# A change to a kernel

A Trainium2 kernel in raw Bass. Each change is traced through the code before it is run; then its result is given, and at the end why.

## The inputs

From the reference program:

~~~python
D_MODEL = 1024
BATCH = 1
SEQ = 512
DEPTH = 1
CONV_WIDTH = D_MODEL
CONV_SIZE = 31
SSM_WIDTH = D_MODEL // 2
SSM_GROUP = 16
SSM_GROUPS = SSM_WIDTH // SSM_GROUP
SSM_STATE = 64
DT_MIN = 0.001
DT_MAX = 0.1
RMS_EPS = 1e-6
LN_EPS = 1e-5
IN_SPLITS = (2 * CONV_WIDTH, CONV_WIDTH, SSM_WIDTH, SSM_WIDTH, D_MODEL, D_MODEL)
IN_WIDTH = sum(IN_SPLITS)
IN_OFFSETS = [int(v) for v in np.cumsum(IN_SPLITS)[:-1]]
DEPTH_2 = 2
N_EVEN = (DEPTH_2 + 1) // 2
N_ODD = DEPTH_2 // 2
NORM_EPS = 1e-6
D_FF = 2816
CONV_WIDTH_2 = D_MODEL // 2
CONV_GROUPS = 8
CONV_TAPS = 3
RWKV_WIDTH = D_MODEL - CONV_WIDTH_2
RWKV_HEAD = 64
RWKV_HEADS = RWKV_WIDTH // RWKV_HEAD
DECAY_RANK = 32
ICLR_RANK = 32
GATE_RANK = 96
RWKV_GN_EPS = 64e-5
RWKV_SHIFT_COLS = 3 * RWKV_WIDTH + DECAY_RANK + ICLR_RANK + GATE_RANK
EVEN_IN = 3 * CONV_WIDTH_2 + RWKV_SHIFT_COLS
MLA_HEADS = 8
Q_RANK = 384
KV_RANK = 256
NOPE_DIM = 128
ROPE_DIM = 64
V_DIM = 128
QK_DIM = NOPE_DIM + ROPE_DIM
ROPE_THETA = 10000.0
def setup_inputs(seed=0):
    out = dict(first_inputs(seed))
    for name, value in second_inputs(seed + 1).items():
        if name != "x":
            out[name + "_2"] = value
    return out
def setup_inputs(seed=0):
    import zlib
    import numpy as np
    out = dict(_drawn_inputs(seed))
    spreads = {}
    factors = {'conv_ln_bias': 3.199,
     'ssm_lambda_re': 8.0,
     'ssm_b_re': 2.859,
     'ssm_b_im': 2.893,
     'ssm_c_re': 2.885,
     'ssm_c_im': 2.822,
     'b_ssm_glu': 8.0,
     'rwkv_w_up_2': 4.399,
     'rwkv_a0_2': 5.451,
     'rwkv_k_k_2': 5.859,
     'rwkv_k_a_2': 8.0,
     'rwkv_ln_w_2': 8.0,
     'rwkv_ln_b_2': 8.0,
     'mla_q_a_norm_2': 8.0,
     'mla_kv_a_norm_2': 8.0,
     'mla_q_norm_2': 8.0,
     'mla_k_norm_2': 8.0}
    for name, (base, spread) in spreads.items():
        noise = np.random.default_rng([zlib.crc32(name.encode()), seed]).standard_normal(out[name].shape)
        drawn = base * np.exp(spread * noise) if base else spread * noise
        out[name] = __import__('jax').numpy.asarray(drawn.astype(out[name].dtype))
    for name, factor in factors.items():
        out[name] = (out[name] * factor).astype(out[name].dtype)
    return out
~~~

## The kernel

This version passes the check below. Parts that the changes do not touch are left out, as marked.

~~~python
import math
from contextlib import ExitStack, contextmanager
import numpy as np
import concourse.bass as bass
from concourse import mybir
F32 = mybir.dt.float32
F32R = mybir.dt.float32r
I32 = mybir.dt.int32
ALU = mybir.AluOpType
ACT = mybir.ActivationFunctionType
AX = mybir.AxisListType.X
P = 128
T = 512
# ... lines 14 to 21 left out
CHUNK = 64
NCH = T // CHUNK
# ... lines 24 to 46 left out
def build(nc, IN, const_small, const_mask, OUT):
    ctx = ExitStack()
    with ctx:
# ... lines 50 to 54 left out
            def put(self, name, shape, dt=F32):
                t = nc.alloc_sbuf_tensor_at(name, shape, dt, offset=self.at)
                n = 4
                for s in shape[1:]:
                    n *= s
                self.at += (n + 63) // 64 * 64
                assert self.at <= end0, (name, self.at, end0)
                return t
# ... lines 63 to 65 left out
        def sem(name):
            return ctx.enter_context(nc.semaphore(name))
# ... lines 68 to 88 left out
        banks = ctx.enter_context(nc.psum_tensor("bank", [P, 8, T], F32))
        bank = [banks[:, i, :] for i in range(8)]
        dve_step, act_step, pool_step = sem("dve_step"), sem("act_step"), sem("pool_step")
        dve_sent, act_sent, pool_sent = Sent(), Sent(), Sent()
# ... lines 93 to 388 left out
        PRODUCT = {"P1": (0, "A11", 0), "P2": (1, "A12", 1), "P6": (2, "N2", 0), "P5": (3, "S1", 2), "P7": (4, "S3", 0),
# ... lines 390 to 392 left out
        PART_OF = (0, 0, 1, 1, 1, 2, 2)
# ... lines 394 to 407 left out
        def part_no(n, part):
            return counted(n, 2, 3) + part + 1
# ... lines 410 to 415 left out
        def part_used(n, blocks):
            if plain(n):
                return all_done(n) + (1 if blocks == (0, 2) else 2)
            return max(product_no(n, name) for name, (block, _, _) in PRODUCT.items() if blocks[0] <= block < blocks[1])
# ... lines 420 to 461 left out
        def gu_hi(act, n, part):
            v = in_half(n)
            b0, b1 = parts(n)[part]
            if part == 0 or plain(n):
                act.wait_ge(gu_in[v % 3], LOADED[n])
            else:
                act.wait_ge(gu_sum, sum_done(n, 1 + part))
# ... lines 469 to 474 left out
        def gu_lo(v_, n, part):
            v = in_half(n)
            b0, b1 = parts(n)[part]
            if not plain(n):
                v_.wait_ge(gu_sum, sum_done(n, 3))
            v_.wait_ge(gu_hi_ready, part_no(n, part))
# ... lines 481 to 515 left out
        def ffn_sp(sp, e):
            for c in range(2):
                n0 = GU_UNITS * e + GU * c
                U = U_F[e] + FFN_HALF * c
# ... lines 520 to 529 left out
        def ffn_pool(pool, e):
# ... lines 531 to 539 left out
            for c in range(2):
                n0 = GU_UNITS * e + GU * c
                U = U_F[e] + FFN_HALF * c
# ... lines 543 to 550 left out
        def ffn_act(act, e):
            s = nc.scalar
            def copy(n, name):
                b_ = gu_bank(n, 2 if name == "p5" else 0)
                act.wait_ge(gu_done, product_no(n, COPY_AFTER[name]))
                if name == "g2":
                    act.wait_ge(act_ready, ACT0 + n)
                    s.activation(gate_t[:, HT:T], b_[:, 0:HT], ACT.Identity).then_inc(gu_copied, 1)
# ... lines 559 to 564 left out
                s.activation(gu_copy_to(n, name), b_[:, 0:HT], ACT.Identity).then_inc(gu_copied, 1)
# ... lines 566 to 588 left out
            for c in range(2):
                n0 = GU_UNITS * e + GU * c
                U = U_F[e] + FFN_HALF * c
# ... lines 592 to 686 left out
        def ffn_dve(v, e):
# ... lines 688 to 723 left out
            for c in range(2):
                n0 = GU_UNITS * e + GU * c
                U = U_F[e] + FFN_HALF * c
# ... lines 727 to 801 left out
                for j in range(DT):
                    if j:
                        x_tile(j - 1)
                    b_ = bank_of(U + 2 * j)[:, :]
                    v.wait_ge(unit_done, U + 2 * j + 2)
                    V.tensor_tensor(b_, b_, R[:, :], ALU.mult).then_inc(dve_step, 1)
                    v.wait_ge(dve_step, dve_sent(dve_step))
                    V.scalar_tensor_tensor(xT[:, j, :], b_, 0.5, xT[:, j, :], ALU.mult, ALU.add).then_inc(group_read, 1)
                    v.wait_ge(group_read, dve_sent(group_read))
                    if c == 0 or e == 1:
# ... lines 812 to 815 left out
                        elif j == 4:
                            for part in range(1, len(parts(n0 + GU))):
                                gu_lo(v, n0 + GU, part)
# ... lines 819 to 824 left out
        def gu_product(pe, n, name, first, last=True):
            block, operand, which = PRODUCT[name]
            part = PART_OF[block]
# ... lines 828 to 830 left out
            sums = 8 * e + (4 if operand == "S3" else 0) if first and operand[0] != "A" else None
            pe.wait_ge(gu_hi_ready, part_no(n, part))
            def high(k):
                if sums is not None:
                    pe.wait_ge(st_hi_ready, sums + k + 1)
                nc.tensor.matmul(out, H[:, block, k, :], state_hi_lo(operand, k)[0], start=name in OPENS and k == 0, stop=False,
                                 skip_group_check=True)
            def low(k):
                if sums is not None:
                    pe.wait_ge(*(turned_lo_wait if operand == "S3" else state_lo_wait)(e, k))
                nc.tensor.matmul(out, H[:, block, k, :], state_hi_lo(operand, k)[1], start=False, stop=False, skip_group_check=True)
# ... lines 842 to 850 left out
            pe.wait_ge(gu_lo_ready, part_no(n, part))
            for k in range(4):
                ins = nc.tensor.matmul(out, L[:, block, k, :], state_hi_lo(operand, k)[0], start=False, stop=k == 3, skip_group_check=True)
# ... lines 854 to 921 left out
        def ffn_pe(pe, e):
            norm_at[e] = norm_no["pe"]
            for c in range(2):
                n0 = GU_UNITS * e + GU * c
                U = U_F[e] + FFN_HALF * c
# ... lines 927 to 948 left out
                last = n0 + 9
                pe.wait_ge(gu_copied, copy_no(last, "g2"))
                pe.wait_ge(gu_gate, GATE0 + counted(last + 1, 0, 1))
                pe.wait_ge(gu_up, counted(last + 1, 0, 2))
# ... lines 953 to 1054 left out
        def b3(x, shape):
            return x.unsqueeze(2).to_broadcast(shape)
# ... lines 1057 to 1117 left out
        def first_pool(pool):
# ... lines 1119 to 1121 left out
            for t_ in (Bblk[0], Bblk[1], CT[0], CT[1]):
                last = g.memset(t_[:, :, :, :], 0.0)
            last.then_inc(zeroed, 1)
            pool.wait_ge(zeroed, pool_sent(zeroed))
            def phases(i):
                p_ = i % 3
                pool.wait_ge(mats_ready, 2)
                g.tensor_tensor(ph_sin[p_][:, :], tidx[:, :], phase[:, i:i + 1].to_broadcast([P, T]), ALU.mult).then_inc(ph_ready, 1)
            def turn_back(i, part):
                c_, s_ = cosT[i % 3][:, :], sinT[i % 3][:, :]
                zr, zi = z_re[i % 2][:, :], z_im[i % 2][:, :]
                if part == 0:
# ... lines 1134 to 1187 left out
        def first_act(act):
# ... lines 1189 to 1215 left out
            def tables(i):
# ... lines 1217 to 1219 left out
                turned = act_sent(act_step)
                s.activation(sinT[p_][:, :], ph_sin[p_][:, :], ACT.Sin, scale=TURN_TO_RAD / TURN).then_inc(tab_ready, 1)
                act.wait_ge(act_step, turned)
# ... lines 1223 to 1344 left out
        def first_dve(v):
# ... lines 1346 to 1364 left out
            dtb = dtr[0:PAIRS, 2:4].unsqueeze(2).to_broadcast([PAIRS, 2, STATE])
# ... lines 1366 to 1449 left out
            g_, b_ = COL["glu_b"], COL["glu_b"] + 4
            v.wait_ge(setup_ps, PAR23_PS)
            V.tensor_copy(par[:, pre_.stop:g_], bank[7][:, pre_.stop - 2 * P:g_ - 2 * P]).then_inc(setup_rd, 1)
            V.tensor_scalar(par[:, g_:b_], bank[7][:, g_ - 2 * P:b_ - 2 * P], 0.5, None, M).then_inc(setup_rd, 1)
            V.tensor_copy(par[:, b_:NPAR], bank[7][:, b_ - 2 * P:NPAR - 2 * P]).then_inc(setup_rd, 1)
# ... lines 1455 to 1483 left out
            def turn_in(i):
# ... lines 1485 to 1487 left out
                mag = sp_col[:, 0, i:i + 1].to_broadcast([P, T])
# ... lines 1489 to 1620 left out
        def first_pe(pe):
# ... lines 1622 to 1735 left out
            def group_sum(b_, j, src):
                r_ = slice(32 * (j % 4), 32 * (j % 4) + 32)
                return mm(bank[b_][r_, :], ones[:, 0:32], src, start=j < 4, stop=j >= DT - 4)
# ... lines 1739 to 1784 left out
                mm(bank[0][:, m_:m_ + 1], tmp[3][:, m_ * P:(m_ + 1) * P], ones[:, 0:1], start=True, stop=False)
                if m_ == 0:
                    pe.wait_ge(o_sq, DT)
                ins = mm(bank[0][:, m_:m_ + 1], tmp[7 % 3][:, m_ * P:(m_ + 1) * P], ones[:, 0:1], start=False, stop=True)
            ins.then_inc(ln_ps, 1)
            pe.wait_ge(o_sq, DT + 1)
            for m_ in range(TT):
                pe.wait_ge(ln_gated, DIAG + m_ + 1)
                mm(bank[7][:, m_ * P:(m_ + 1) * P], ones[:, :], tmp[4][:, m_ * P:(m_ + 1) * P], start=True, stop=True).then_inc(ln_ps, 1)
        a = Map(ARENA)
        yc = a.put("yc", [P, 4, T])
        rT = a.put("rT", [P, 4, T])
        kT_at = a.at
        kT = a.put("kT", [P, 4, T])
# ... lines 1799 to 1815 stand in the diff
        z25 = a.put("z25", [P, T])
        pad = a.put("pad", [P, T + 8])
        masks = a.put("masks", [P, 10, CHUNK])
        lora_g = a.put("lora_g", [P, T])
        a_w = a.put("a_w", [P, 4, T])
# ... lines 1821 to 1834 stand in the diff
        b = Map(prep2_at)
        q_ += [b.put(f"prep{k}", [P, T]) for k in range(16, 20)]
        mixH = Map(kT_at).put("mixH", [P, DT, T], F32R)
        mixL = Map(b_w_at).put("mixL", [P, DT, T], F32R)
        ld_mask, MASKS_LOADED = ld_ssm, 96 + 64
        rw = {nm: sem("rw_" + nm) for nm in (
            "shifted", "rk_w", "rate", "vt_ps", "vt_rd", "z_act", "lr_ps", "sig_act", "csum", "exp_act", "kk_dve", "kk_sq", "kk_ps", "kk_max",
            "kk_root", "prep", "bon_in", "bon_ps", "bon_out", "tr_ps", "tr_rd", "gr_ps", "gr_rd", "nt_rd", "hv_ps", "hv_rd",
            "dinit", "nl", "m1_ps", "m1_rd", "d_ps", "d_rd", "xz_ps", "x_rd", "z_rd", "ft_ps", "ft_rd",
            "e_rd", "pt_ps", "pt_rd", "q_ps", "q_rd", "ch_ps", "ch_rd", "yi_ps", "gn_dve",
            "gn_act", "gn_ps", "g_ps", "done", "seen")}
        E_LEVELS = 5
        def d_no(w, lv, e_):
            both = lv < E_LEVELS - 1
            return w * (4 * E_LEVELS - 2) + 4 * lv + (2 if both else 1) * e_
        def d_read(w, lv, kind, e_):
            both = lv < E_LEVELS - 1
            return w * (4 * E_LEVELS - 2) + 4 * lv + (2 if both and kind == "dt" else 0) + e_ + 1
        def dt_init(w, e_):
            return 4 * w + e_ + 1
        def d_init(w, e_):
            return 4 * w + 2 + e_ + 1
        GRAMS = ["nt", "nt2", "dm", "h", "rb", "rk"]
        OTHER_HALF = ("nt2", "dm")
        MASKED = ["dm", "h", "rb", "rk"]
        def gr_no(w, kind):
            return 6 * w + GRAMS.index(kind) + 1
# ... lines 1862 to 1868 stand in the diff
                return bank[6 + i]
            if w == 0 and name in ("nt", "rb"):
                return bank[4 + i]
            if name == "nt2":
                return bank[2 + i]
            return bank[i if name in ("nt", "b", "a") else 2 + i]
        def gn_bank(w, jj):
            return bank[(2 if w == 0 else 4) + jj]
        def gate_bank(w, jj):
            return bank[(2 if w == 0 else 6) + jj]
        def part(c):
            return slice(64 * c, 64 * c + 64)
        def mask_b(k):
            return masks[:, k:k + 1, :].to_broadcast([P, NCH, CHUNK])
        def m4(ap2):
            return ap2.rearrange("p (m c) -> p m c", m=4)
        def b8(ap2):
            return ap2.rearrange("p (g c) -> p g c", c=CHUNK)
        def jm(ap2):
            return ap2.rearrange("p (j m c) -> p j m c", j=2, c=CHUNK)
        def chunks_of(x, w, c):
            return x[:, 2 * w:2 * w + 2, :].rearrange("p j (m c t) -> p j m c t", c=2, t=CHUNK)[:, :, :, c, :]
        def chunk_at(x, jj, c):
            return x[:, c % 2, part(4 * jj + c // 2)]
        def chunk_half(x, jj, c, e_):
            return x[part(e_), c % 2, part(4 * jj + c // 2)]
# ... lines 1895 to 1900 left out
        def even_pool(pool):
# ... lines 1902 to 1908 left out
            for c in range(15):
                split_lo(pool, U_EC - 3 + c)
                if c >= 2 and c % 3 == 2 and c < 14:
# ... lines 1912 to 1916 left out
                    g.tensor_tensor(Q(9), rT[:, J, :], kT[:, J, :], ALU.mult).then_inc(pool_step, 1)
# ... lines 1918 to 1920 left out
                elif c >= 3 and c % 3 == 0:
# ... lines 1922 to 1924 left out
                    g.tensor_tensor(rT[:, J, :], rT[:, J, :], Q(3), ALU.mult).then_inc(rw["rk_w"], 1)
# ... lines 1926 to 1928 left out
            for w in range(2):
                for lv in range(E_LEVELS):
                    for jj in range(2):
                        if lv == 0:
                            pool.wait_ge(rw["nt_rd"], 2 * w + jj + 1)
                        n_ = 2 * E_LEVELS * w + 2 * lv + jj
                        if n_ >= 2:
                            pool.wait_ge(rw["m1_ps"], n_ - 1)
                        g.tensor_tensor(b8(Nl[:, jj, :]), b8(NT[:, jj, :]), mask_b(1 + lv), ALU.mult).then_inc(rw["nl"], 1)
            for u in range(U_EO + 2, U_F[1]):
                split_lo(pool, u)
        def even_act(act):
            s = nc.scalar
            act.wait_ge(unit_done, U_EI)
            act.dma_start(masks[:, :, :], const_mask[:, 0:10 * CHUNK].rearrange("p (k c) -> p k c", c=CHUNK)).then_inc(ld_mask, 16)
# ... lines 1944 to 1962 left out
            def values_out(J):
                act.wait_ge(rw["vt_ps"], J + 1)
                s.activation(v_tok[:, J, :], bank[7][:, :], ACT.Copy).then_inc(rw["vt_rd"], 1)
# ... lines 1966 to 1990 left out
            def operand_out(w, name):
                for jj in range(2):
                    src = op_bank(name, jj, w)[:, :]
                    if name == "nt2":
                        act.wait_ge(rw["gr_ps"], gr_no(w, "nt2"))
                        s.activation(NT[:, jj, :], src, ACT.Copy).then_inc(rw["nt_rd"], 1)
                    elif name == "hv":
                        act.wait_ge(rw["hv_ps"], 2 * w + jj + 1)
                        s.activation(hv[:, jj, :], src, ACT.Copy).then_inc(rw["hv_rd"], 1)
                    elif name in ("b", "k", "a"):
                        i = TURNS[w].index(name)
                        act.wait_ge(rw["tr_ps"], 6 * w + 2 * i + jj + 1)
                        s.activation({"b": b_tok, "k": k_tok, "a": a_tok}[name][:, jj, :], src, ACT.Copy).then_inc(rw["tr_rd"], 1)
            def mix_hi(j, src):
                s.activation(mixH[:, j, :], src, ACT.Identity).then_inc(h_hi2, 1)
            def group_squares(w):
                for jj in range(2):
                    act.wait_ge(rw["gn_dve"], 4 * w + jj + 1)
                    s.activation(tmp[1 + jj][:, :], rT[:, 2 * w + jj, :], ACT.Square).then_inc(rw["gn_act"], 1)
# ... lines 2010 to 2017 left out
            def group_gates(w):
                for jj in range(2):
                    act.wait_ge(rw["g_ps"], 2 * w + jj + 1)
                    s.activation(tmp[1 + jj][:, :], gate_bank(w, jj)[:, :], ACT.Copy).then_inc(rw["gn_act"], 1)
            def group_affine(w, jj):
                j = 2 * w + jj
                act.wait_ge(rw["gn_dve"], 4 * w + 2 + jj + 1)
                s.activation(rT[:, j, :], rT[:, j, :], ACT.Identity, scale=pc("ln_w", j), bias=pc("ln_b", j)).then_inc(rw["gn_act"], 1)
            for name in ("nt2", "b", "a"):
                operand_out(0, name)
            for w in range(2):
                for lv in range(E_LEVELS):
                    for jj in range(2):
                        n_ = 2 * E_LEVELS * w + 2 * lv + jj
                        act.wait_ge(rw["m1_ps"], n_ + 1)
                        s.activation(M1[:, jj, :], bank[jj][:, :], ACT.Copy).then_inc(rw["m1_rd"], 1)
                    if w == 0:
                        for name in LEVEL_FILL[lv]:
                            operand_out(0, name)
                        continue
                    if lv == 0:
                        group_squares(0)
                        act.wait_ge(rw["gr_ps"], gr_no(1, "rk"))
                        act.wait_ge(rw["tr_ps"], 12)
                    elif lv == 1:
                        group_logs(0)
                    elif lv == 2:
                        group_roots(0)
                    elif lv == 4:
                        group_gates(0)
                        for jj in range(2):
# ... lines 2049 to 2057 stand in the diff
                            operand_out(1, name)
            for j in range(2):
                act.wait_ge(rw["done"], j + 1)
                mix_hi(4 + j, rT[:, j, :])
            split_hi(act, U_EO + 2)
            group_squares(1)
            split_hi(act, U_EO + 3)
            group_logs(1)
            group_roots(1)
            group_gates(1)
            group_affine(1, 0)
            split_hi(act, U_EO + 4)
            group_affine(1, 1)
            act.wait_ge(rw["done"], 3)
            mix_hi(6, rT[:, 2, :])
            split_hi(act, U_EO + 5)
            act.wait_ge(rw["done"], 4)
            mix_hi(7, rT[:, 3, :])
# ... lines 2076 to 2088 left out
        def even_dve(v):
# ... lines 2090 to 2095 left out
            V.memset(tmp[5][:, :].rearrange("p (c t) -> p c t", t=CHUNK)[:, :, 0:1], 0.0).then_inc(dve_step, 1)
# ... lines 2097 to 2105 left out
            def shift_in(n_):
                dst = ((rT, kT, vT)[n_ // 4][:, n_ % 4, :] if n_ < 12 else (z24, z25)[n_ - 12][:, :])
# ... lines 2108 to 2120 left out
            for J in range(5):
# ... lines 2122 to 2163 left out
                if J < 4:
                    v.wait_ge(rw["exp_act"], 3 * J + 3)
                    V.tensor_copy(wend[:, J, :], Q(3).rearrange("p (c t) -> p c t", t=CHUNK)[:, :, CHUNK - 1]).then_inc(dve_step, 1)
# ... lines 2167 to 2170 left out
                    V.scalar_tensor_tensor(a_w[:, J, :], Q(6), -1.0, Q(5), M, M).then_inc(dve_step, 1)
# ... lines 2172 to 2179 left out
                    v.wait_ge(dve_step, dve_sent(dve_step))
                elif j < 0:
                    shift_in(11)
            def last_conv(n_):
                if n_ == 0:
                    V.tensor_tensor(pad[:, 2:2 + T], tmp[0][:, :], tmp[1][:, :], M).then_inc(dve_step, 1)
                elif n_ == 1:
                    V.tensor_scalar(tmp[2][:, :], pad[:, 0:T], pc("ecw", 3), None, M).then_inc(dve_step, 1)
                elif n_ == 2:
                    V.scalar_tensor_tensor(tmp[2][:, :], pad[:, 1:1 + T], pc("ecw", 7), tmp[2][:, :], M, A).then_inc(dve_step, 1)
                elif n_ == 3:
                    V.scalar_tensor_tensor(tmp[2][:, :], pad[:, 2:2 + T], pc("ecw", 11), tmp[2][:, :], M, A).then_inc(dve_step, 1)
                else:
                    V.tensor_tensor(yc[:, 3, :], tmp[2][:, :], tmp[3][:, :], M).then_inc(dve_step, 1)
# ... lines 2194 to 2199 stand in the diff
                V.tensor_tensor(b8(dst[:, jj, :]), b8(op_bank(name, jj, w)[:, :]), mask_b(k), M).then_inc(rw["gr_rd"], 1)
                v.wait_ge(rw["gr_rd"], dve_sent(rw["gr_rd"]))
            def inverse_start(w):
                for jj in range(2):
                    dt_ = b8(DTm[:, jj, :])
                    v.wait_ge(rw["gr_ps"], gr_no(w, "nt"))
                    V.tensor_tensor(dt_, b8(op_bank("nt", jj, w)[:, :]), mask_b(0), M).then_inc(dve_step, 1)
                    v.wait_ge(dve_step, dve_sent(dve_step))
                    V.tensor_tensor(dt_, dt_, eye_b, A).then_inc(rw["dinit"], 1)
                    dve_sent(rw["dinit"])
            def operand_out(w, name):
                if name == "nt":
                    inverse_start(w)
                for jj in range(2):
                    if name in MASKED:
                        masked_out(w, name, jj)
                    if name == "dm":
                        d_ = b8(Dm[:, jj, :])
                        V.tensor_tensor(d_, d_, eye_b, A).then_inc(rw["dinit"], 1)
                        v.wait_ge(rw["dinit"], dve_sent(rw["dinit"]))
            def group_center(w):
                for jj in range(2):
                    y_ = rT[:, 2 * w + jj, :]
# ... lines 2223 to 2225 left out
            def group_scale(w, jj):
                y_ = rT[:, 2 * w + jj, :]
# ... lines 2228 to 2230 left out
            def group_finish(w, jj):
                y_ = rT[:, 2 * w + jj, :]
# ... lines 2233 to 2239 left out
                V.tensor_tensor(mixL[:, j, :], src, mixH[:, j, :].bitcast(F32), S).then_inc(h_lo2, 1)
            for name in ("nt", "dm", "h", "rb"):
                operand_out(0, name)
            for w in range(2):
                J = lambda jj: 2 * w + jj
                if w:
                    group_center(0)
                for lv in range(E_LEVELS):
                    if lv < E_LEVELS - 1:
                        for jj in range(2):
                            v.wait_ge(rw["d_ps"], d_no(w, lv, jj) + 1)
                            V.tensor_tensor(Dm[:, jj, :], bank[4 + jj][:, :], Dm[:, jj, :], A).then_inc(rw["d_rd"], 1)
                            dve_sent(rw["d_rd"])
                    for jj in range(2):
# ... lines 2254 to 2260 stand in the diff
                    if w and lv < 4:
                        lo_out(lv, yc[:, lv, :])
# ... lines 2263 to 2288 stand in the diff
                        V.scalar_tensor_tensor(Sm[:, jj, part(c + 1)], bank[4 + jj][:, part(c)], wend[:, J(jj), c:c + 1],
                                               chunk_at(Qm, jj, c), M, A).then_inc(rw["ch_rd"], 1)
                        dve_sent(rw["ch_rd"])
                    if w == 0:
                        for name in OPERAND_FILL[c - 1]:
                            operand_out(1, name)
                    elif c == 1:
                        for j in range(2):
                            lo_out(4 + j, rT[:, j, :])
                for c in range(2):
                    v.wait_ge(rw["yi_ps"], 2 * w + c + 1)
                    V.tensor_copy(chunks_of(rT, w, c), jm(bank[6 + c][:, :])).then_inc(rw["e_rd"], 1)
                    v.wait_ge(rw["e_rd"], dve_sent(rw["e_rd"]))
            group_center(1)
            for jj in range(2):
                group_scale(1, jj)
            for jj in range(2):
                group_finish(1, jj)
                lo_out(6 + jj, rT[:, 2 + jj, :])
# ... lines 2308 to 2325 left out
        def even_pe(pe):
# ... lines 2327 to 2368 left out
            LEFT = {"nt": b_w, "nt2": b_w, "dm": a_w, "h": kT, "rb": b_w, "rk": kT}
            RIGHT = {"nt": a_w, "nt2": a_w, "dm": b_w, "h": a_w, "rb": rT, "rk": rT}
            def operand(w, name):
                for jj in range(2):
# ... lines 2373 to 2382 left out
                    elif name == "k":
                        pe.wait_ge(rw["gr_rd"], masked_no(w, "dm", jj))
# ... lines 2385 to 2390 left out
                    elif name == "hv":
                        if w == 0:
                            pe.wait_ge(rw["tr_rd"], 4 + jj + 1)
                        pe.wait_ge(rw["gr_rd"], masked_no(w, "h", jj))
                    elif name == "rb" and w == 0:
                        pe.wait_ge(rw["dinit"], dt_init(0, jj))
                    elif name == "rk" and w == 0:
                        pe.wait_ge(rw["hv_rd"], jj + 1)
                    elif name == "rb":
                        pe.wait_ge(rw["hv_rd"], 2 * w + jj + 1)
                    elif name == "rk":
                        pe.wait_ge(rw["gr_rd"], masked_no(w, "rb", jj))
                    if name in ("b", "k", "a"):
                        arr = {"b": b_w, "k": kT, "a": a_w}[name]
# ... lines 2405 to 2407 left out
                    elif name == "hv":
                        blocks(out, lambda c, g_: st(Hm, c, jj, g_), lambda c, g_: tk(v_tok, c, jj, g_, 2 * w), rw["hv_ps"])
                if name in GRAMS:
                    for J in range(2 * w, 2 * w + 2):
                        for m_ in range(TT):
                            for e_, c in ((0, 0), (1, 1), (0, 1), (1, 0)):
                                t_ = part(2 * m_ + c)
                                half = part(1 - c if name in OTHER_HALF else c)
                                ins = mm(op_bank(name, e_, w)[half, part(4 * (J % 2) + m_)], LEFT[name][part(e_), J, t_], RIGHT[name][part(e_), J, t_],
                                         start=True, stop=True)
                    ins.then_inc(rw["gr_ps"], 1)
            def st(x, c, e_, g_):
                return x[part(c), e_, part(g_)]
            def tk(x, c, e_, g_, first=0):
                return x[part(c), first + g_ // 4, part(2 * (g_ % 4) + e_)]
            def blocks(out, lhs, rhs, done):
                for g_ in range(NCH):
                    for c in range(2):
                        ins = mm(out[part(c), part(g_)], lhs(c, g_), rhs(c, g_), start=True, stop=True)
                ins.then_inc(done, 1)
            def inverse_sides(e_):
                for g_ in range(NCH):
                    for c in range(2):
                        ins = mm(bank[e_][part(c), part(g_)], st(Nl, 1 - c, e_, g_), st(Dm, 1 - c, e_, g_), start=True, stop=True)
                ins.then_inc(rw["m1_ps"], 1)
            def inverse_grow(e_, both):
                for g_ in range(NCH):
                    if both:
                        for c in range(2):
                            ins_d = mm(bank[4 + e_][part(1 - c), part(g_)], st(DTm, c, e_, g_), st(M1, c, e_, g_), start=True, stop=True)
                    for c in range(2):
                        ins = mm(bank[6 + e_][part(c), part(g_)], st(M1, c, e_, g_), st(DTm, c, e_, g_), start=True, stop=True)
# ... lines 2440 to 2442 left out
            def turned(first, pairs, done, stop=True):
                for g_ in range(NCH):
                    for n_, (lhs, rhs) in enumerate(pairs):
                        for c, e_ in ((0, 0), (1, 1), (0, 1), (1, 0)):
                            ins = mm(bank[first + c][part(e_), part(g_)], lhs(c, e_, g_), rhs(c, e_, g_),
                                     start=n_ == 0 and (stop or g_ == 0), stop=stop and n_ == len(pairs) - 1)
                ins.then_inc(done, 1)
            def group_means(w):
                for jj in range(2):
                    pe.wait_ge(rw["e_rd"], 2 * w + 2)
                    mm(gn_bank(w, jj)[:, :], bones[:, :], rT[:, 2 * w + jj, :], start=True, stop=True).then_inc(rw["gn_ps"], 1)
            def group_sums(w):
                for jj in range(2):
                    pe.wait_ge(rw["gn_act"], 10 * w + jj + 1)
                    mm(gn_bank(w, jj)[:, :], bones[:, :], tmp[1 + jj][:, :], start=True, stop=True).then_inc(rw["gn_ps"], 1)
            def group_gate(w):
                for jj in range(2):
                    if w == 0:
                        pe.wait_ge(rw["gn_act"], 2 + jj + 1)
                    c_ = slice(P * (2 * w + jj), P * (2 * w + jj) + P)
                    mm(gate_bank(w, jj)[:, :], lora_g[:, c_], z25[:, :], start=True, stop=True).then_inc(rw["g_ps"], 1)
# ... lines 2464 to 2469 stand in the diff
                    if first:
                        pe.wait_ge(rw["dinit"], d_init(w, e_))
                        pe.wait_ge(rw["tr_rd"], 6 * w + (4 if w else 2) + e_ + 1)
                    else:
                        pe.wait_ge(rw["d_rd"], w * (4 * E_LEVELS - 2) + 4 * (lv - 1) + e_ + 1)
                        if looped:
                            pe.sem_inc(rw["seen"])
                    inverse_sides(e_)
                if between:
                    between()
                for e_ in range(2):
                    pe.wait_ge(rw["m1_rd"], 2 * E_LEVELS * w + 2 * lv + e_ + 1)
                    if first:
                        pe.wait_ge(rw["dinit"], dt_init(w, e_))
                        if w:
                            pe.wait_ge(rw["e_rd"], e_ + 1)
                        else:
                            pe.wait_ge(rw["gr_rd"], masked_no(0, "rb", e_))
                    else:
                        pe.wait_ge(rw["d_rd"], w * (4 * E_LEVELS - 2) + 4 * (lv - 1) + 2 + e_ + 1)
                        if looped:
                            pe.sem_inc(rw["seen"])
# ... lines 2492 to 2500 stand in the diff
                with pe.Fori(1, FULL) as lv:
                    level(1, lv, looped=True)
                level(1, FULL, last=True, between=lambda: group_gate(0))
            for w in range(2):
                J = lambda jj: 2 * w + jj
                if w == 0:
                    levels_first_half()
# ... lines 2508 to 2523 stand in the diff
                vt = lambda c, e_, g_: tk(v_tok, c, e_, g_, 2 * w)
# ... lines 2525 to 2535 stand in the diff
                def from_state(c, jj):
                    for e_ in range(2):
                        ins = mm(bank[6 + c % 2][part(e_), part(4 * jj + c // 2)], state(c, jj, e_), a_w[part(e_), J(jj), part(c)],
                                 start=False, stop=c >= 6 and jj == 1)
                    return ins
                for c in range(1, 7):
                    for jj in range(2):
                        if c == 1:
                            pe.wait_ge(rw["pt_rd"], 2 * w + 2)
                            pe.wait_ge(rw["q_rd"], 2 * w + 1)
                        else:
                            pe.wait_ge(rw["ch_rd"], 12 * w + 2 * (c - 2) + jj + 1)
                        for e_ in range(2):
# ... lines 2549 to 2556 stand in the diff
                        ins.then_inc(rw["yi_ps"], 1)
                    if w == 0:
                        for name in OPERAND_FILL[c - 1]:
                            operand(1, name)
                for jj in range(2):
                    pe.wait_ge(rw["ch_rd"], 12 * w + 10 + jj + 1)
                    ins = from_state(7, jj)
                ins.then_inc(rw["yi_ps"], 1)
            unit(pe, U_EO, 6, mixH, mixL, stop=False, ready=(h_lo2, MIX0))
            group_means(1)
            unit(pe, U_EO + 1, 6, mixH, mixL, stop=False)
            group_sums(1)
            group_gate(1)
# ... lines 2570 to 2625 left out
        mla = {nm: sem("mla_" + nm) for nm in (
            "sel", "angle", "table", "c_sq", "c_ps", "c_root", "c_norm", "c_hi", "c_lo", "pe_gain",
            "side_ps", "side_rd", "sq", "ss_mm", "qs_rd", "qs_ps", "q_root", "k_root", "q_scale", "rk",
# ... lines 2629 to 2651 left out
        def odd_act(act):
            s = nc.scalar
            act.wait_ge(unit_done, U_OI)
            act.dma_start(pos_i[:, :], IN["positions_2"][0:1, :].to_broadcast([P, T])).then_inc(lsem, 16)
# ... lines 2656 to 2663 left out
            def c_root(g_, dst, dim):
                act.wait_ge(mla["c_ps"], g_ + 1)
                s.activation(dst[:, :], bank[5 - g_][:, :], ACT.Sqrt, scale=1.0 / dim, bias=EPS6).then_inc(mla["c_root"], 1)
# ... lines 2667 to 2688 left out
            for m_ in range(20):
# ... lines 2690 to 2701 left out
                elif m_ == 15:
                    act.wait_ge(mla["rope_t"], 4)
                    odd_tiles = qp[:, :, :].rearrange("p h (i two c) -> p h i two c", two=2, c=P)[:, :, :, 1, :]
# ... lines 2705 to 2721 left out
            for h in range(AH_):
                for part, (b_, lo_, hi_) in enumerate(((4, PTO[0], PTO[1]), (6, PTO[2], TRI[TT]))):
                    if part and h + 1 < AH_:
                        exps(h + 1, TILE_ORDER[:2])
                    act.wait_ge(mla["t_ps"], 3 * h + (1, 3)[part])
                    if h >= 2:
                        act.wait_ge(mla["o_ps"], h - 1)
                    s.activation(probT[h % 2][:, lo_:hi_], bank[b_][:, 0:hi_ - lo_], ACT.Copy).then_inc(mla["t_act"], 1)
# ... lines 2730 to 2748 left out
        def odd_dve(v):
# ... lines 2750 to 2761 left out
            V.tensor_copy(selp_f[:, 0:100:33], bones[:, 0:1].to_broadcast([P, 4])).then_inc(dve_step, 1)
            dve_sent(dve_step)
            V.tensor_copy(selp_f[:, 128:228:33], bones[:, 64:65].to_broadcast([P, 4])).then_inc(dve_step, 1)
            v.wait_ge(dve_step, dve_sent(dve_step))
            V.tensor_copy(sel_pe[:, 0:4], bones[:, 64:65].to_broadcast([P, 4])).then_inc(mla["sel"], 1)
# ... lines 2767 to 2771 left out
            def c_norm(g_, rr, js, gname):
                v.wait_ge(mla["c_root"], g_ + 1)
# ... lines 2774 to 2843 left out
            def k_scale(h):
                b_ = side_bank("key", h)
                v.wait_ge(mla["side_ps"], side_no("key", h))
                V.tensor_tensor(kp[:, h, :], b_[:, :], kdup[:, :], M).then_inc(dve_step, 1)
                dve_sent(dve_step)
                V.tensor_tensor(kn[:, h, :], b_[:, :], kn[:, h, :], M).then_inc(mla["side_rd"], 1)
                dve_sent(mla["side_rd"])
            for m_ in range(20):
# ... lines 2852 to 2865 left out
                if m_ == 9:
                    v.wait_ge(mla["k_root"], 1)
                    V.reciprocal(rk8[0:64, :], rk8[0:64, :]).then_inc(mla["rk"], 1)
                    dve_sent(mla["rk"])
# ... lines 2870 to 2939 left out
        def odd_pe(pe):
            mm, tr = nc.tensor.matmul, nc.tensor.transpose
            q = norm_no["pe"]
            def c_sum(g_, tiles, first):
                for n_, t_ in enumerate(tiles):
                    pe.wait_ge(mla["c_sq"], first + n_ + 1)
                    ins = mm(bank[5 - g_][:, :], ones[:, :], t_[:, :], start=n_ == 0, stop=n_ == len(tiles) - 1)
                ins.then_inc(mla["c_ps"], 1)
            def side(what, i):
# ... lines 2949 to 2962 left out
                else:
                    pe.wait_ge(mla["rk"], 1)
                    r_ = slice(32 * (i % 2), 32 * (i % 2) + 32)
                    col = 32 * (i % 2) + i // 2
                    ins = mm(out, ident[r_, col:col + 1].to_broadcast([32, P]), rk8[r_, :], start=True, stop=True)
                ins.then_inc(mla["side_ps"], 1)
            def head_sum(m_):
# ... lines 2970 to 2974 left out
                else:
                    b_, h = (bank[5], m_) if m_ < 8 else (bank[4], m_ - 12)
                    r_ = slice(32 * (h % 2), 32 * (h % 2) + 32)
                    ins = mm(b_[r_, :], sel[:, h // 2, :], s_, start=m_ < 2, stop=m_ >= 18)
# ... lines 2979 to 3060 left out
            for h in range(AH_):
# ... lines 3062 to 3072 left out
                for s_ in range(TT):
                    for i in range(s_, TT):
                        o_ = PTO[s_] + (i - s_) * P
                        b_ = (4, 5, 6, 6)[s_]
                        o_ -= PTO[min(s_, 2)]
                        ins = tr(bank[b_][:, o_:o_ + P], prob[h % 2][:, TRI[i] + s_ * P:TRI[i] + (s_ + 1) * P], ident[:, :])
# ... lines 3079 to 3179 left out
def constants():
# ... lines 3181 to 3183 left out
    blocks = (i[:, None] // 64 == i[None, :] // 64).astype(np.float32)
# ... lines 3185 to 3190 left out
    same = s // CHUNK == t // CHUNK
    masks = []
    for m_ in (1, 2, 4, 8, 16, 32):
        masks.append((s // (2 * m_) == t // (2 * m_)) & (s // m_ % 2 == 0) & (t // m_ % 2 == 1))
    masks.append(masks[0].T)
    masks.append(same & (s < t))
    masks.append(same & (s <= t))
    masks.append(i[:, None] == i[None, :])
    masks = [np.concatenate([x[0:64, 0:64], x[64:128, 64:128]]).astype(np.float32) for x in masks]
    masks.append(np.where(t <= s, 0.0, NEG).astype(np.float32))
    masks.append(np.eye(P, dtype=np.float32)[(i // 32 ^ 1) * 32 + i % 32])
    masks.append((s == 64 + t % 64).astype(np.float32))
    masks.append((s == 64 + (t % 64 + 32) % 64).astype(np.float32))
    return (np.ascontiguousarray(np.concatenate([eye, one, blocks, small], 1)),
            np.ascontiguousarray(np.concatenate(masks, 1)))
# ... lines 3206 to 3214 left out
def kernel(**inputs):
# ... lines 3216 to 3232 left out
    return r.results[0]["out"]
~~~

## The check

Each version is built for the chip and then run in the instruction-level simulator with its race detector on. The run must end, and the outputs must be finite and agree with the reference within bounds. A version can fail by a data race, a semaphore race, a deadlock, NaN or inf, wrong values, a read of memory that it has not written, or a refusal by the build. The simulator fills memory that was never written with NaN and refuses most reads of bytes that still belong to an earlier tile.

## Change 1, to the kernel above

~~~diff
--- before.py
+++ after.py
@@ -1799,17 +1799,17 @@
         prep_at = a.at
         NT = a.put("NT", [P, 2, T])
         DTm = a.put("DTm", [P, 2, T])
-        b_tok = a.put("b_tok", [P, 2, T])
+        Xm = a.put("Xm", [P, 2, T])
         k_tok = a.put("k_tok", [P, 2, T])
-        hv = a.put("hv", [P, 2, T])
+        Dm = a.put("Dm", [P, 2, T])
         PT = a.put("PT", [P, 2, T])
         Qm = a.put("Qm", [P, 2, T])
         Sm = a.put("Sm", [P, 2, T])
         b_w_at = a.at
         b_w = a.put("b_w", [P, 4, T])
         prep2_at = a.at
-        Dm = a.put("Dm", [P, 2, T])
-        a_tok = a.put("a_tok", [P, 2, T])
+        hv_a_tok = a.put("hv_a_tok", [P, 4, T])
+        hv, a_tok = hv_a_tok[:, 0:2, :], hv_a_tok[:, 2:4, :]
         vT = a.put("vT", [P, 4, T])
         z24 = a.put("z24", [P, T])
         lora = a.put("lora", [P, T])
@@ -1821,14 +1821,23 @@
         wend = a.put("wend", [P, 4, NCH])
         v_tok = a.put("v_tok", [P, 4, T])
         b = Map(hH_at)
-        Grb = b.put("Grb", [P, 2, T])
+        Grb_b_tok = b.put("Grb_b_tok", [P, 4, T])
+        Grb, b_tok = Grb_b_tok[:, 0:2, :], Grb_b_tok[:, 2:4, :]
         Grk = b.put("Grk", [P, 2, T])
         Nl = b.put("Nl", [P, 2, T])
         M1 = b.put("M1", [P, 2, T])
-        Xm = b.put("Xm", [P, 2, T])
         Zm = b.put("Zm", [P, 2, T])
         Hm = b.put("Hm", [P, 2, T])
         assert b.at <= ARENA
+        def st_and_tk(x, c, e_, g_):
+            i0, i1 = NCH * e_ + g_, 2 * NCH + NCH * (g_ // 4) + 2 * (g_ % 4) + e_
+            return x[part(c), :, :].rearrange("p a (n t) -> p (a n) t", t=CHUNK)[:, i0:i1 + 1:i1 - i0, :]
+        def two_results(rows, b_, g_):
+            return bank[b_ + g_ // 4][rows, :].rearrange("p (two m c) -> p two m c", two=2, c=CHUNK)[:, :, g_ % 4, :]
+        def results(b_, i):
+            return banks[:, b_:b_ + 2, 4 * CHUNK * i:4 * CHUNK * (i + 1)]
+        def halves(ap2):
+            return ap2.rearrange("p (j c) -> p j c", j=2)
         b = Map(prep_at)
         q_ = [b.put(f"prep{k}", [P, T]) for k in range(16)]
         assert b.at == b_w_at
@@ -1862,7 +1871,7 @@
         def masked_no(w, kind, i):
             return 8 * w + 2 * MASKED.index(kind) + i + 1
         OPERAND_FILL = [["nt", "nt2"], ["dm", "b"], ["k", "a"], ["h"], ["hv", "rb"], ["rk"]]
-        LEVEL_FILL = [["k", "hv"], [], [], [], ["rk"]]
+        LEVEL_FILL = [["k", "hv"], [], [], [], []]
         TURNS = [("b", "a", "k"), ("b", "k", "a")]
         def op_bank(name, i, w=0):
             if w == 0 and name in ("nt2", "h"):
@@ -2049,9 +2058,9 @@
                             group_affine(0, jj)
                     if lv < 4:
                         mix_hi(lv, yc[:, lv, :])
-                for jj in range(2):
-                    act.wait_ge(rw["xz_ps"], 4 * w + 2 + jj + 1)
-                    s.activation(Zm[:, jj, :], bank[2 + jj][:, :], ACT.Copy).then_inc(rw["z_rd"], 1)
+                act.wait_ge(rw["xz_ps"], 2 * w + 2)
+                s.activation(halves(Xm[:, 1, :]), results(2, 1), ACT.Copy).then_inc(rw["x_rd"], 1)
+                s.activation(halves(Zm[:, 1, :]), results(2, 0), ACT.Copy).then_inc(rw["z_rd"], 1)
                 if w == 0:
                     for names in OPERAND_FILL:
                         for name in names:
@@ -2194,6 +2203,7 @@
                 v.wait_ge(dve_step, dve_sent(dve_step))
             v.wait_ge(ld_mask, MASKS_LOADED)
             eye_b = mask_b(9)
+            eye_jm = masks[:, 9:10, :].unsqueeze(1).to_broadcast([P, 2, 4, CHUNK])
             def masked_out(w, name, jj):
                 dst, k = {"dm": (Dm, 6), "h": (Hm, 7), "rb": (Grb, 8), "rk": (Grk, 8)}[name]
                 v.wait_ge(rw["gr_ps"], gr_no(w, name))
@@ -2254,7 +2264,7 @@
                         v.wait_ge(rw["d_ps"], d_no(w, lv, jj) + (2 if lv < E_LEVELS - 1 else 1))
                         V.tensor_tensor(DTm[:, jj, :], bank[6 + jj][:, :], DTm[:, jj, :], A).then_inc(rw["d_rd"], 1)
                         v.wait_ge(rw["d_rd"], dve_sent(rw["d_rd"]))
-                    if w == 0 and lv == E_LEVELS - 1:
+                    if w == 0 and lv == 0:
                         operand_out(0, "rk")
                     if w == 0:
                         last_conv(lv)
@@ -2263,26 +2273,24 @@
                     if w and lv == 3:
                         for jj in range(2):
                             group_scale(0, jj)
-                for jj in range(2):
-                    v.wait_ge(rw["xz_ps"], 4 * w + jj + 1)
-                    V.tensor_copy(Xm[:, jj, :], bank[jj][:, :]).then_inc(rw["x_rd"], 1)
-                    dve_sent(rw["x_rd"])
+                v.wait_ge(rw["xz_ps"], 2 * w + 1)
+                V.tensor_copy(halves(Xm[:, 0, :]), results(0, 1)).then_inc(rw["x_rd"], 1)
+                V.tensor_copy(halves(Zm[:, 0, :]), results(0, 0)).then_inc(rw["z_rd"], 1)
                 if w:
                     for jj in range(2):
                         group_finish(0, jj)
                 v.wait_ge(rw["pt_ps"], w + 1)
                 for c in range(2):
-                    V.tensor_tensor(b8(PT[:, c, :]), b8(bank[4 + c][:, :]), eye_b, A).then_inc(rw["pt_rd"], 1)
+                    V.tensor_tensor(jm(PT[:, c, :]), results(4 + 2 * c, 1).rearrange("p j (m c) -> p j m c", c=CHUNK), eye_jm, A).then_inc(rw["pt_rd"], 1)
                     dve_sent(rw["pt_rd"])
+                for c in range(2):
+                    V.tensor_tensor(chunks_of(a_w, w, c), results(4 + 2 * c, 0).rearrange("p j (m c) -> p j m c", c=CHUNK), chunks_of(rT, w, c), A).then_inc(rw["ft_rd"], 1)
+                    v.wait_ge(rw["ft_rd"], dve_sent(rw["ft_rd"]))
                 v.wait_ge(rw["q_ps"], w + 1)
                 for c in range(2):
                     wend_b = wend[:, 2 * w:2 * w + 2, c::2].unsqueeze(3).to_broadcast([P, 2, 4, CHUNK])
                     V.tensor_tensor(jm(Qm[:, c, :]), jm(bank[c][:, :]), wend_b, M).then_inc(rw["q_rd"], 1)
                     v.wait_ge(rw["q_rd"], dve_sent(rw["q_rd"]))
-                v.wait_ge(rw["ft_ps"], 2 * w + 1)
-                for c in range(2):
-                    V.tensor_tensor(chunks_of(a_w, w, c), jm(bank[2 + c][:, :]), chunks_of(rT, w, c), A).then_inc(rw["ft_rd"], 1)
-                    v.wait_ge(rw["ft_rd"], dve_sent(rw["ft_rd"]))
                 for c in range(1, 7):
                     for jj in range(2):
                         v.wait_ge(rw["ch_ps"], 12 * w + 2 * (c - 1) + jj + 1)
@@ -2464,6 +2472,20 @@
             for name in ("nt", "nt2", "dm", "b", "a", "h", "rb"):
                 operand(0, name)
             FULL = E_LEVELS - 1
+            def blocks_of_two(e_):
+                for g_ in range(NCH):
+                    for c in range(2):
+                        ins = mm(two_results(part(c), 2 * e_, g_), st(DTm, c, e_, g_),
+                                 st_and_tk(hv_a_tok, c, e_, g_),
+                                 start=True, stop=True)
+                ins.then_inc(rw["xz_ps"], 1)
+            def turned_two():
+                for g_ in range(NCH):
+                    for c, e_ in ((0, 0), (1, 1), (0, 1), (1, 0)):
+                        ins = mm(two_results(part(e_), 4 + 2 * c, g_), st(Xm, c, e_, g_),
+                                 st_and_tk(Grb_b_tok, c, e_, g_),
+                                 start=True, stop=True)
+                ins.then_inc(rw["pt_ps"], 1)
             def level(w, lv, first=False, last=False, between=None, looped=False):
                 for e_ in range(2):
                     pe.wait_ge(rw["nl"], 2 * E_LEVELS * w + 2 * lv + e_ + 1)
@@ -2492,9 +2514,10 @@
                     inverse_grow(e_, not last)
             def levels_first_half():
                 level(0, 0, first=True, between=lambda: [operand(0, name) for name in LEVEL_FILL[0]])
+                operand(0, "rk")
                 with pe.Fori(1, FULL) as lv:
                     level(0, lv, looped=True)
-                level(0, FULL, last=True, between=lambda: operand(0, "rk"))
+                level(0, FULL, last=True)
             def levels_second_half():
                 level(1, 0, first=True, between=lambda: group_means(0))
                 group_sums(0)
@@ -2508,16 +2531,13 @@
                 else:
                     levels_second_half()
                 for e_ in range(2):
-                    pe.wait_ge(rw["d_rd"], d_read(w, E_LEVELS - 1, "dt", e_))
-                    blocks(bank[e_], lambda c, g_: st(DTm, c, e_, g_), lambda c, g_: tk(a_tok, c, e_, g_), rw["xz_ps"])
-                for e_ in range(2):
+                    pe.wait_ge(rw["d_rd"], d_read(w, E_LEVELS - 1, "dt", 1))
                     pe.wait_ge(rw["hv_rd"], 2 * w + e_ + 1)
                     if w:
                         pe.wait_ge(rw["gn_act"], 6 + e_ + 1)
                     else:
                         pe.wait_ge(rw["gr_rd"], masked_no(0, "rk", e_))
-                    blocks(bank[2 + e_], lambda c, g_: st(DTm, c, e_, g_), lambda c, g_: st(hv, c, e_, g_), rw["xz_ps"])
-                stX = lambda c, e_, g_: st(Xm, c, e_, g_)
+                    blocks_of_two(e_)
                 stZ = lambda c, e_, g_: st(Zm, c, e_, g_)
                 bt = lambda c, e_, g_: tk(b_tok, c, e_, g_)
                 kt = lambda c, e_, g_: tk(k_tok, c, e_, g_)
@@ -2525,11 +2545,12 @@
                 rb = lambda c, e_, g_: st(Grb, c, e_, g_)
                 rk = lambda c, e_, g_: st(Grk, c, e_, g_)
                 pe.wait_ge(rw["x_rd"], 2 * w + 2)
-                turned(4, [(stX, bt)], rw["pt_ps"])
+                pe.wait_ge(rw["gr_rd"], masked_no(w, "rb", 1))
+                turned_two()
                 pe.wait_ge(rw["z_rd"], 2 * w + 2)
                 turned(0, [(bt, stZ), (kt, vt)], rw["q_ps"])
                 pe.wait_ge(rw["gr_rd"], masked_no(w, "rk", 1))
-                turned(2, [(stX, rb)], rw["ft_ps"])
+                pe.wait_ge(rw["ft_rd"], 2 * w + 2)
                 turned(6, [(stZ, rb), (vt, rk)], rw["ft_ps"], stop=False)
                 def state(c, jj, e_):
                     return chunk_half(Qm, jj, 0, e_) if c == 1 else Sm[part(e_), jj, part(c)]
@@ -2549,8 +2570,7 @@
                             ins = mm(bank[4 + jj][part(e_), part(c)], chunk_half(PT, jj, c, e_), state(c, jj, e_), start=True, stop=True)
                         ins.then_inc(rw["ch_ps"], 1)
                     if c == 1:
-                        pe.wait_ge(rw["ft_rd"], 2 * w + 2)
-                        pe.wait_ge(rw["ft_ps"], 2 * w + 2)
+                        pe.wait_ge(rw["ft_ps"], w + 1)
                     for jj in range(2):
                         ins = from_state(c, jj)
                     if c == 6:
~~~

### Trace

1. Hunks in order.
- Layout: `Xm` takes the `b_tok` slot, `Dm` the `hv` slot; `hv` and `a_tok` become halves of `hv_a_tok` at `prep2_at`; `b_tok` joins `Grb` at `hH_at`, moving `Grk`, `Nl` and `M1`. Helpers `st_and_tk`, `two_results`, `results` and `halves` are added.
- `LEVEL_FILL[4]` loses `rk`.
- ACT copies X and Z for e=1 from banks 2-3; DVE copies X and Z for e=0 from banks 0-1.
- DVE: `eye_jm`; `rk` masked at level 0; PT and ft read from banks 4-7, with ft now before q.
- PE: `blocks_of_two`, `turned_two`, `rk` before the `Fori`; `xz_ps` 2 per w, `ft_ps` 1 per w; waits moved.

2. Space. In the arena, slots of equal size are exchanged: `NT` to `Sm` is still 16 T-rows, so `b.at == b_w_at` holds. `hv_a_tok` is 4 rows, as `Dm` plus `a_tok` were. At `hH_at`: 4+2+2+2+2+2 = 14 rows, as before. No growth.

3. Do the new aliases clobber live data? `mixL` starts at `b_w_at`, so rows 4-5 now lie on `hv`. `lo_out(4 + j, ...)` writes them at w=1, c==1, after DVE has waited for `ch_ps`; PE issued the last `hv` read, `blocks_of_two`, earlier, and matmuls complete in program order, as the Trainium skill's TensorE page states. Rows 6-7 fall on `a_tok` as before. `Dm` on prep8-9 is first written after `gr_ps` for "dm"; that is the same gate the old `Dm` had, and PE's bonus reads come before it on PE's queue if they use prep9. The exact `Q` map is left out. `M1` and `b_tok` at `hH_at` are written only after `m1_ps` and `tr_ps`, behind all earlier PE reads of that region.

4. Index check of `st_and_tk`. For e=0, g=0: i0=0, i1=16, step 16, two blocks. For e=1, g=3: i0=11, i1=16+6+1=23, step 12. For e=1, g=7: i0=15, i1=16+8+6+1=31, step 16. First block is `st`'s `[e, part(g)]`; second, in rows 2-3, is `tk`'s `[g//4, part(2*(g%4)+e)]`. `hv` and `Grb` are first halves, `a_tok` and `b_tok` second. The slices never reach step 0, and the end 32 is in bounds.

5. Output check. `two_results` for g=5 gives bank b_+1, columns 64-127 and 320-383: one bank per matmul, 128 columns. `results(b_, 0)` is the st product (Z, ft), `results(b_, 1)` the tk product (X, PT), with j = g//4. `halves(Xm[:, 0, :])` puts g=5 at 256+64, which is `part(5)`. Correct. For `jm(PT[:, c, :])`, j m c again gives g=4j+m; `eye_jm` repeats mask 9 over both. Each matmul has `start=True, stop=True`; it clears bits in its bank and quadrants but no data, so later columns do not damage earlier ones.

6. Legality. Vector inputs: one PSUM tensor each, three free dimensions at most ([2,4,64]). Reading two banks in one instruction is something the Trainium skill's advanced-details page allows. Writes go to SBUF fp32. Legal.

7. Semaphore counts. `xz_ps`: 2 per w; DVE waits 2w+1, ACT 2w+2. `x_rd`: one from DVE, one from ACT; PE waits 2w+2, which both must supply. Could w=1 increments meet the w=0 wait? They follow `xz_ps` of w=1, which PE issues after that wait. `z_rd` is the same. The dropped `dve_sent(rw["x_rd"])` has no printed consumer. `ft_ps`: 1 per w, waited at `w + 1`.

8. `blocks_of_two` operands. `d_read(..., 1)` covers both DTm halves; `hv_rd` 2w+e+1 covers `hv[:, e]`; `a_tok` was waited at the first level (`tr_rd` 4, then 12). Banks 2-3 are written only at e=1, after `masked_no(0, "rk", 1)` for w=0, or `gn_act` 8 for w=1. Banks 0-1 were emptied by `m1_rd`.

9. `turned_two` writes banks 4-7. The final DT read of 6-7 is under `d_rd`; `Dm` reads of 4-5 came earlier on DVE. `Xm` is under `x_rd`, `Grb` under the new `rb` wait, `b_tok` under the same `tr_rd`. Then `turned(0)` overwrites banks 0-1 after both `x_rd` and `z_rd`. `turned(6)` and `ch` follow `ft_rd`, which DVE signals after PT. `a_w` is ready before `from_state`.

10. Moved `rk`. PE waits `hv_rd` first, so banks 2-3 are drained; ACT does `hv` at lv 0 after `m1_ps`. DVE does `d_ps` for level 0, then `gr_ps` 6. PE's next wait on DVE, `d_rd` of level 0, precedes that. `gr_rd` order dm, h, rb, rk is kept. No cycle.

11. Cycle in the tail? PE: turned_two, turned(0), wait `ft_rd`. DVE: `pt_ps`, ft, then `q_ps`. `q_ps` is issued before PE waits for `ft_rd`. No cycle. At w=1, `group_finish` depends on ACT work placed before ACT's `xz_ps` wait.

12. What did the old order give away? Formerly ft followed q on DVE, so PE's `ft_rd` wait at c==1 implied `q_rd` 2w+2. Now it does not, while c==1 waits only `q_rd` 2w+1. `operand(1, "nt")` then writes banks 0 and 1, and DVE may still be reading `bank[1]` for `Qm[:, 1]`. A wait for "nt" would sit in the left-out lines at the head of `operand`; every printed branch there ("k", "hv", "rb", "rk") waits for its own bank's reader. The deciding line is not printed. `nt2` on banks 2-3 is safe through `x_rd` and `z_rd`. From c=2 on, `ch_rd` follows q on DVE.

13. Weighing: the operand pairing, banks and counts close. The riskiest new access is the four-bank write of `turned_two`, closed by the `d_rd` wait before and `ft_rd` after. The one remaining exposure is the bank 1 reuse by `nt`, a possible data race if no explicit `q_rd` wait is there; no printed line shows that fault. The forecast is a pass.

Verdict before the run: it passes the check (chance of passing: 77 in 100).

### Result

The version failed with a data race.

~~~text
PsumBankConflict: PSUM bank conflict (core 0): PE WRITE(bank) and the earlier DVE READ(bank) both use PSUM bank 1, partitions 64-95, and nothing orders them: the earlier instruction is DVE instruction #1019 and engine PE is only synchronized with DVE instructions through #1018.
Prior Instruction I-9043 : DVE TensorTensor wait:S[rw_q_rd]>=1 out=[dt.float32@Qm_152_set+512:[[1024, 128], [1, 512]]] in=[dt.float32@bank_set+512:[[4096, 128], [1, 512]], dt.float32@wend_164_set+1:[[32, 128], [2, 8], [0, 64]]] op=AluOpType.mult  update:S[rw_q_rd]++1
Current Instruction I-18944 :  PE Matmult out=[dt.float32@bank_set+262656:[[4096, 64], [1, 64]]] in=[dt.float32@a_w_163_set+132160:[[2048, 64], [1, 64]], dt.float32@b_w_154_set+132160:[[2048, 64], [1, 64]]] start_tensor_calc=True stop_tensor_calc=True tile_size=(64, 64) tile_position=(64, 64) 
~~~

## Trying a fix

Step 12 names this exposure. DVE #1019 is the read of `bank[1]` for `Qm[:, 1]`; PE knows DVE only through #1018 because it waits `q_rd` at `2 * w + 1`. The PE write, from `a_w` and `b_w`, is `operand(1, "nt")`. PE needs `q_rd` at `2 * w + 2` first.

~~~diff
--- before.py
+++ after.py
@@ -2571,4 +2571,5 @@
                         ins.then_inc(rw["ch_ps"], 1)
                     if c == 1:
+                        pe.wait_ge(rw["q_rd"], 2 * w + 2)
                         pe.wait_ge(rw["ft_ps"], w + 1)
                     for jj in range(2):
~~~

The new wait stands where the old `ft_rd` wait implied the same thing, before `operand(1, "nt")` and, at w=1, before `unit`. DVE signals both `q_rd` counts after `q_ps`, which PE has already issued, so no cycle arises. The counts are two per w, and nothing is allocated. The remaining risk is a second fault later in the run, in the w=1 half or the moved buffers, which the first conflict hid; the printed waits show none. Chance of passing: 84 in 100.

The patched version passed the check.

The run confirms the cause and the count: with `q_rd` at `2 * w + 2` the check passes; the patched version was not run on a chip. The patch cures the fault. It holds `from_state(1, jj)` behind the second q copy, which it does not need, though the old `ft_rd` wait did so too. By reading, the same wait directly before the `OPERAND_FILL` loop at w=0 would serve; that placement was not run. At w=1 the `ch_rd` wait of c=2 already gives this order.

## Why change 1 failed

The deciding rule comes from the message and from the Trainium skill's PSUM page: a TensorE write and a VectorE read of one bank and quadrant must be ordered. Before the change, DVE did ft after q, so PE's `ft_rd` wait at `if c == 1:` implied both q copies. An overlap on a chip raises `PSUM_COLLISION` and can give wrong `Qm`. The simulator's message shows that nothing orders them, not that they would overlap in time on a chip.

The trace in hindsight. Step 12 traced the exact pair, bank and lost wait, then left it open: "A wait for "nt" would sit in the left-out lines". Nothing printed gave such a wait. The assumption that "nt" might carry one, by likeness with "k", "hv", "rb" and "rk", was never supported.

Step 13's "no printed line shows that fault" leans on the left-out head of `operand`; the printed diff shows the lost order. Its forecast of a pass was wrong, and the access that it ranked riskiest, `turned_two`, was not the one that failed. The trace named no second fault, and the patched version showed none.

To carry over. When a change reorders two blocks on one engine, list what each wait on the later block used to imply about the earlier one, and find what restores it before the next access that conflicts with the earlier block, in SBUF or PSUM. In PSUM, another engine's access to the same bank and quadrant conflicts. If no printed line gives that order, do not assume that a left-out line does.
